# A change to a kernel

A Trainium2 kernel in raw Bass. Each change is traced through the code before it is run; then its result is given, and at the end why.

## The inputs

From the reference program:

~~~python
D_MODEL = 1024
BATCH = 1
SEQ = 1024
DEPTH = 1
ATT_HEADS = 8
ATT_HEAD_DIM = 64
ATT_WIDTH = ATT_HEADS * ATT_HEAD_DIM
Q_BLOCK = 128
FORGET_BIAS_CENTER = 2.0
GM_GROUPS = 4
GM_GROUP_DIM = 128
GM_WIDTH = GM_GROUPS * GM_GROUP_DIM
GM_CHUNK = 128
PEER_HEADS = 8
PEER_KEY_DIM = 256
PEER_HALF = PEER_KEY_DIM // 2
N_KEYS = 128
N_EXPERTS = N_KEYS * N_KEYS
PEER_TOPK = 16
PEER_TOK_BLOCK = 128
IN_COLS = 3 * ATT_WIDTH + ATT_HEADS + 2 * GM_WIDTH + 2 * D_MODEL
SPLIT_POINTS = (ATT_WIDTH, 2 * ATT_WIDTH, 3 * ATT_WIDTH, 3 * ATT_WIDTH + ATT_HEADS,
                3 * ATT_WIDTH + ATT_HEADS + 2 * GM_WIDTH,
                3 * ATT_WIDTH + ATT_HEADS + 2 * GM_WIDTH + D_MODEL)
EPS = 1e-6
kernel_name = "fox_gmlp_peer_adaln_hybrid"
_drawn_inputs = setup_inputs
def setup_inputs(seed: int = 0) -> dict:
    key = jax.random.key(seed)
    ks = jax.random.split(key, 20)
    nrm = jax.random.normal
    L, D = DEPTH, D_MODEL
    return {
        "x": nrm(ks[0], (BATCH, SEQ, D), jnp.float32),
        "c": nrm(ks[1], (BATCH, D), jnp.float32),
        "w_mod": nrm(ks[2], (L, D, 6 * D), jnp.float32) * (0.5 * D ** -0.5),
        "b_mod": nrm(ks[3], (L, 6 * D), jnp.float32) * 0.02,
        "norm1_g": 1.0 + 0.05 * nrm(ks[4], (L, D), jnp.float32),
        "w_in": nrm(ks[5], (L, D, IN_COLS), jnp.float32) * D ** -0.5,
        "b_forget": FORGET_BIAS_CENTER + 0.5 * nrm(ks[6], (L, ATT_HEADS), jnp.float32),
        "ln_v_g": 1.0 + 0.05 * nrm(ks[7], (L, GM_WIDTH), jnp.float32),
        "w_spatial": nrm(ks[8], (L, GM_GROUPS, GM_CHUNK, GM_CHUNK), jnp.float32) * GM_CHUNK ** -0.5,
        "b_spatial": 1.0 + 0.1 * nrm(ks[9], (L, GM_GROUPS, GM_CHUNK), jnp.float32),
        "w_branch_a": nrm(ks[10], (L, ATT_WIDTH, D), jnp.float32) * ATT_WIDTH ** -0.5,
        "w_branch_b": nrm(ks[11], (L, GM_WIDTH, D), jnp.float32) * GM_WIDTH ** -0.5,
        "w_out": nrm(ks[12], (L, D, D), jnp.float32) * D ** -0.5,
        "norm2_g": 1.0 + 0.05 * nrm(ks[13], (L, D), jnp.float32),
        "w_query": nrm(ks[14], (L, D, PEER_HEADS * PEER_KEY_DIM), jnp.float32) * D ** -0.5,
        "sub_keys": nrm(ks[15], (L, PEER_HEADS, 2, N_KEYS, PEER_HALF), jnp.float32) * PEER_HALF ** -0.5,
        "expert_u": nrm(ks[16], (L, N_EXPERTS, D), jnp.float32) * D ** -0.5,
        "expert_v": nrm(ks[17], (L, N_EXPERTS, D), jnp.float32) * PEER_HEADS ** -0.5,
        "final_g": 1.0 + 0.05 * nrm(ks[18], (D,), jnp.float32),
    }
def setup_inputs(seed=0):
    import zlib
    import numpy as np
    out = dict(_drawn_inputs(seed))
    spreads = {}
    factors = {'b_mod': 3.358,
     'norm1_g': 4.522,
     'b_forget': 2.716,
     'ln_v_g': 8.0,
     'b_spatial': 4.318,
     'norm2_g': 14.066}
    for name, (base, spread) in spreads.items():
        noise = np.random.default_rng([zlib.crc32(name.encode()), seed]).standard_normal(out[name].shape)
        drawn = base * np.exp(spread * noise) if base else spread * noise
        out[name] = __import__('jax').numpy.asarray(drawn.astype(out[name].dtype))
    for name, factor in factors.items():
        out[name] = (out[name] * factor).astype(out[name].dtype)
    return out
~~~

## The kernel

This version passes the check below. Parts that the changes do not touch are left out, as marked.

~~~python
from contextlib import ExitStack
import concourse.bass as bass
from concourse import mybir
F32 = mybir.dt.float32
F32R = mybir.dt.float32r
BF16 = mybir.dt.bfloat16
F16 = mybir.dt.float16
U32 = mybir.dt.uint32
ALU = mybir.AluOpType
ACT = mybir.ActivationFunctionType
AX = mybir.AxisListType
P = 128
D = 1024
SEQ = 1024
KD = D // P
TT = SEQ // P
HALF = 512
NH, DH = 8, 64
AW = NH * DH
GG, GD = 4, 128
GW = GG * GD
PH, TOPK, NKEYS = 8, 16, 128
PHALF = 128
NEXP = NKEYS * NKEYS
EPS = 1e-6
CW = 256
COL_K, COL_V, COL_F = AW, 2 * AW, 3 * AW
# ... lines 28 to 34 stand in the diff
LOWEST = -3.0e38
KB = 1024
BASE = 20992
KEEP = 16512
class Core:
    def __init__(self, nc, ctx):
        self.nc, self.ctx, self.kept = nc, ctx, KEEP
        self.psum = ctx.enter_context(nc.psum_tensor("psum", [P, 8, HALF], F32))
        self.early, self.early_sems = ExitStack(), []
        self.bank = [self.psum[:, n, :] for n in range(8)]
    def sem(self, name, lasting=False):
        early = self.early if not lasting else None
        s = (early or self.ctx).enter_context(self.nc.semaphore(name))
        if early:
            self.early_sems.append(s)
        return s
# ... lines 51 to 58 left out
    def sems(self, name, n, lasting=False):
        return [self.sem(f"{name}{k}", lasting) for k in range(n)]
# ... lines 61 to 68 left out
    def at(self, name, kb, shape, dt=F32):
        return self.nc.alloc_sbuf_tensor_at(name, shape, dt, offset=BASE + int(kb * KB))
    def dram(self, name, shape, dt=F32):
        return self.nc.dram_tensor(name, shape, dt, kind="Internal").ap()
# ... lines 73 to 78 left out
class Halves:
    def __init__(self, core, name, kb_hi, kb_lo, shape):
        self.hi = core.at(name + "_hi", kb_hi, shape, F32R)
        self.lo = core.at(name + "_lo", kb_lo, shape, F32R)
def passes(w, x):
    return ((w.lo, x.hi), (w.hi, x.lo), (w.hi, x.hi))
class WeightRing:
    FREE = 4
    def __init__(self, core, tag, kb, kb_halves=None):
# ... lines 88 to 93 left out
        self.products = core.sem(f"{tag}_products")
        self.evicted = core.sem(f"{tag}_evicted")
    def load(self, sp, s, i, parts, ahead=False):
# ... lines 97 to 102 left out
    def split_hi(self, nc, act, s, i, unit, parts=1):
        act.wait_ge(self.loaded[s], (i + 1) * 16 * parts)
        act.wait_ge(self.products, unit + 1)
        nc.scalar.activation(self.halves[s].hi[:], self.raw[s][:], ACT.Copy).then_inc(self.hi_done[s], 1)
    def split_lo(self, unit_of, eng, s, i, unit):
        eng.wait_ge(self.hi_done[s], i + 2)
        eng.wait_ge(self.products, unit + 1)
        unit_of.tensor_tensor(self.halves[s].lo[:], self.raw[s][:], self.halves[s].hi[:].bitcast(F32),
                                ALU.subtract).then_inc(self.lo_done[s], 1)
# ... lines 112 to 116 left out
    def channels_unit(self, nc, pe, bank, s, nb, x, half, unit, kbs=range(KD), xk=0):
# ... lines 118 to 128 left out
def split(nc, hi, lo, src):
    nc.vector.tensor_copy(hi, src)
    nc.vector.drain()
    return nc.vector.tensor_tensor(lo, src, hi.bitcast(F32), ALU.subtract)
class ModProduct:
    def __init__(self, core, t, tag, kb, bank, kb_row, parts):
        self.t, self.bank = t, [core.bank[bank + s] for s in range(2)]
        self.row = core.at(f"{tag}_row", kb_row, [1, parts * D])
        self.row_done, self.turned = core.sem(f"{tag}_row_done"), core.sem(f"{tag}_turned")
# ... lines 138 to 141 left out
    def load(self, sp, w_mod, first, n, before=0):
# ... lines 143 to 150 left out
    def multiply(self, nc, pe, n, before=0):
# ... lines 152 to 159 left out
    def turn(self, nc, pe, out, n):
# ... lines 161 to 163 left out
        last.then_inc(self.turned, 1)
    def evict(self, nc, act, n, before=0):
# ... lines 166 to 168 left out
        with act.Fori(0, n) as i:
            for s in range(2):
                act.wait_ge(self.multiplied[s], i + (before + 2))
                nc.scalar.activation(self.row[0:1, bass.ds(i * D + (before * D + s * HALF), HALF)], self.bank[s][0:1, :],
                                     ACT.Copy).then_inc(self.evicted[s], 1)
def finish_mod(nc, dve, t, columns, a, b, g, first, end, scale, shift):
    cols = slice(first * KD, end * KD)
# ... lines 176 to 181 left out
class Norm:
    def __init__(self, core, tag, kb_xn, kb_tmp, xs):
# ... lines 184 to 187 left out
        self.ss_done, self.ms_done, self.root_done, self.xn_done, self.turned, self.affine, self.halved, self.saved = (
            core.sem(f"{tag}_{n}") for n in ("ss_done", "ms_done", "root_done", "xn_done", "turned", "affine", "halved", "saved"))
# ... lines 190 to 199 left out
    def scale(self, nc, dve):
        dve.wait_ge(self.ss_done, 1)
        nc.vector.tensor_scalar(self.ss[:], self.ss[:], 1.0 / D, EPS, ALU.mult, ALU.add).then_inc(self.ms_done, 1)
# ... lines 203 to 205 left out
        for t in range(TT):
            nc.vector.tensor_scalar(self.xn[:, t, :], self.xs[:, t, :], self.rstd[:, t:t + 1], None, ALU.mult).then_inc(self.xn_done, 1)
def prepare(nc, core, t, x, c, w_mod, b_mod, norm1_g, norm2_g, ln_v_g, b_forget, norm):
    rows = core.at("pr_rows", 0, [P, P])
# ... lines 210 to 216 left out
    with nc.Block() as block:
        @block.sync
        def _(sp):
            one = lambda v: v.rearrange("a (k p) -> (a k) p", p=P)
# ... lines 221 to 272 left out
def normalise(nc, core, norm, a, b, ident, h, ahead, scaled=False, save=None):
    xn, tmp = norm.xn, norm.tmp
    turned, affine, halved, xn_done = norm.turned, norm.affine, norm.halved, norm.xn_done
    units = [(k, half) for k in range(KD) for half in range(2)]
    with nc.Block() as block:
# ... lines 278 to 285 left out
        def _(act):
            if not scaled:
                norm.square(nc, act)
            for n, (k, half) in enumerate(units):
# ... lines 290 to 292 left out
                nc.scalar.activation(tmp[n % 4][:], core.bank[n % 4][:], ACT.Identity, bias=b[:, k:k + 1],
                                     scale=a[:, k:k + 1]).then_inc(affine, 1)
# ... lines 295 to 312 left out
def project(nc, core, t, ring, w_in, h, u_t, gv, v):
    staged = [core.at(f"pj_staged{k}", 160 + 2 * k, [P, HALF]) for k in range(4)]
    stored, staged_free = core.sems("pj_stored", 4, lasting=True), core.sem("pj_staged_free")
# ... lines 316 to 319 left out
    placed, pair, unit = [], 0, 0
    for kind, n, col, per in groups:
        placed.append((kind, n, col, per, pair, unit))
        pair, unit = pair + n, unit + 2 * n * per
    def stage_uses(kind):
        return {"qk": 0, "gate": 4, "f": 12}[kind]
    with nc.Block() as block:
# ... lines 327 to 389 left out
        def _(pool):
            pool.sem_inc(staged_free, 1)
            for kind, n, col, per, pair, unit in placed:
                if kind not in ("qk", "gate"):
                    continue
                to = t.qk_dram if kind == "qk" else t.gate_dram
# ... lines 396 to 409 left out
def gmlp(nc, core, t, w_mod, w_spatial, b_spatial, u_t, gv, y):
# ... lines 411 to 414 left out
    vn = core.at("gm_vn", 120, [P, TT, GW])
# ... lines 416 to 419 left out
    turned, var_done, root_done, wt_done, vn_done, mixed, read = (
        core.sem(f"gm_{n}") for n in ("turned", "var_done", "root_done", "wt_done", "vn_done", "mixed", "read"))
    nz_done, ln_done, cum_done, stored = (core.sem(f"gm_{n}") for n in ("nz_done", "ln_done", "cum_done", "stored"))
# ... lines 423 to 426 left out
    with nc.Block() as block:
# ... lines 428 to 454 left out
        def _(dve):
# ... lines 456 to 485 left out
            for n, (g, half) in enumerate(units):
                dve.wait_ge(mixed, n + 1)
                x = tmp[n % 2][:]
                to = slice(half * HALF, (half + 1) * HALF)
# ... lines 490 to 523 left out
def attention(nc, core, t, v, y, ahead):
    PRIME = 4
# ... lines 526 to 534 left out
    scored, logits, shifted, exped, turned, copied_a, copied_v, summed, normed = (
        core.sem(f"at_{n}") for n in ("scored", "logits", "shifted", "exped", "turned", "copied_a", "copied_v",
                                      "summed", "normed"))
    y_turned, y_hi, vh_in = core.sem("at_y_turned"), core.sem("at_y_hi"), core.sems("at_vh_in", 2)
    vh = [core.at(f"at_vh{s}", 169 + 2 * s, [P, TT, DH]) for s in range(2)]
    NU = 2 * TT
# ... lines 541 to 558 left out
    with nc.Block() as block:
# ... lines 560 to 599 left out
            def weigh(i, u):
                s, qt = u // TT, u % TT
                pe.wait_ge(copied_a, i * NU + (u + 1 + PRIME))
                pe.wait_ge(copied_v, i * late(NU) + (late(u + 1) + PRIME))
                pe.wait_ge(normed, i * NU + (u - 1 + PRIME))
                if qt == 0:
                    pe.wait_ge(vh_in[s], (i + 1) * 16)
                for kt in range(qt + 1):
                    last = nc.tensor.matmul(core.bank[6 + u % 2][:, 0:DH], prob_t[u % 2][:, kt, :],
                                            vh[s][:, kt, :], start=kt == 0, stop=kt == qt)
                last.then_inc(summed, 1)
# ... lines 611 to 621 left out
        def _(dve):
# ... lines 623 to 626 left out
            def shift(i, u):
# ... lines 628 to 636 left out
                nc.vector.tensor_tensor_reduce(out=logit[u % 2][:, 0:n], in0=ps[:, 0:n], in1=decay[s][:, 0:n], scale=1.0,
                                               scalar=LOWEST, op0=ALU.add, op1=ALU.max,
                                               accum_out=mx[:, u % 4:u % 4 + 1]).then_inc(logits, 1)
# ... lines 640 to 657 left out
            for n in range(8):
                to = slice((n % 2) * HALF, (n % 2 + 1) * HALF)
# ... lines 660 to 663 left out
        def _(act):
            act.sem_inc(exped, PRIME)
            act.sem_inc(copied_a, PRIME)
            def exp(i, u):
# ... lines 668 to 671 left out
                nc.scalar.activation(prob[u % 4][:, 0:n], logit[u % 2][:, 0:n], ACT.Exp, bias=neg[:, u % 4:u % 4 + 1],
                                     scale=DH ** -0.5, accum_out=total[:, u % 4:u % 4 + 1]).then_inc(exped, 1)
# ... lines 674 to 680 left out
            for n in range(8):
                to = slice((n % 2) * HALF, (n % 2 + 1) * HALF)
# ... lines 683 to 686 left out
def merge(nc, core, t, ring, w_a, w_b, y, m, ahead):
    gate = [core.at(f"mg_gate{b}", 160 + 8 * b, [P, 2, SEQ]) for b in range(2)]
    part = [core.at(f"mg_part{k}", 192 + 2 * k, [P, HALF]) for k in range(4)]
    gate_in, gate_used = core.sems("mg_gate_in", 2), core.sem("mg_gate_used")
    NPAIR, U = D // (2 * CW), 8
    gates = t.gate_dram.rearrange("(a n) t -> n a t", a=2)
    with nc.Block() as block:
        @block.sync
        def _(sp):
            for i in (0, 1):
                for s in range(2):
                    cols = slice((2 * i + s) * CW, (2 * i + s + 1) * CW)
# ... lines 699 to 722 left out
        def _(dve):
            dve.sem_inc(ring.evicted, 4)
            dve.sem_inc(gate_used, 4)
            with dve.Fori(0, NPAIR) as i:
                for s in range(2):
                    for j in range(U):
                        b, half, side = j // 4, j // 2 % 2, j % 2
                        to = slice(half * HALF, (half + 1) * HALF)
# ... lines 731 to 743 left out
        def _(pe):
            pe.sem_inc(ring.products, ring.FREE + 1)
            with pe.Fori(0, NPAIR) as i:
                for s in range(2):
                    ring.ready(pe, s, i)
                    for j in range(U):
                        b, half, side = j // 4, j // 2 % 2, j % 2
                        ring.channels_unit(nc, pe, core.bank[j % 4], s, b, y, half, i * 2 * U + (s * U + j),
                                           kbs=range(4 * side, 4 * side + 4))
def residual(nc, core, t, ring, x, w_out, m, xs):
# ... lines 754 to 757 left out
    with nc.Block() as block:
# ... lines 759 to 783 left out
        def _(dve):
            dve.sem_inc(ring.evicted, 4)
            dve.wait_ge(g_in, 16)
            with dve.Fori(0, NPAIR) as i:
                dve.wait_ge(x_in, i * 16 + 16)
                for s in range(2):
                    cols = bass.ds(i * 2 * CW + s * CW, CW)
# ... lines 791 to 804 left out
def retrieve(nc, core, t, ring, sk, sk_in, w_query, h, pick_i, pick_j, gate):
# ... lines 806 to 824 left out
    with nc.Block() as block:
# ... lines 826 to 924 left out
        def _(dve):
# ... lines 926 to 940 left out
            def search(h, s):
                dve.wait_ge(sc_copied, h * 4 + 8)
                nc.vector.memset(einv[:], 0.0)
                rows = [(tt, p) for tt in range(TT) for p in range(2)]
# ... lines 945 to 960 left out
            def locate(s):
# ... lines 962 to 967 left out
                nc.vector.tensor_tensor(best[:], best[:], esum[:].unsqueeze(2).to_broadcast([P, TT, TOPK]),
                                        ALU.subtract).then_inc(shifted, 1)
# ... lines 970 to 1016 left out
def scatter(nc, core, t, pick_i, pick_j, gate, g_row, g_gate):
    G, B = 16, t.WB
    NG = B // G
    it, jt = core.at("sc_it", 168, [P, SEQ], F16), core.at("sc_jt", 170, [P, SEQ], F16)
    gp = [core.at(f"sc_g{k}", 172 + 2 * k, [P, SEQ], F16) for k in range(2)]
    GATE_SCALE = 2.0 ** 15
# ... lines 1023 to 1025 left out
    hot_i, hot_g0, hot_g1 = ([core.at(f"sc_{n}{s}", places.pop(), [P, G // 2, NKEYS, 2], F16) for s in range(4)]
                             for n in ("hi", "hg", "hl"))
    hot_g = [hot_g0, hot_g1]
    w = [core.at(f"sc_w{s}", 32 * s, [P, NKEYS, B]) for s in range(2)]
    turned, copied, iota_done = (core.sem(f"sc_{n}") for n in ("turned", "copied", "iota_done"))
    hot_dve, placed, evicted = (core.sem(f"sc_{n}") for n in ("hot_dve", "placed", "evicted"))
    stored, w_free = core.sems("sc_stored", 2), core.sems("sc_w_free", 2)
    with nc.Block() as block:
# ... lines 1034 to 1039 left out
        def _(pe):
            for a, src in enumerate((pick_i, pick_j, gate)):
# ... lines 1042 to 1044 left out
                last.then_inc(turned, 1)
        @block.scalar
        def _(act):
            for a, dst in enumerate((it, jt)):
                act.wait_ge(turned, a + 1)
                nc.scalar.activation(dst[:], core.psum[:, 2 * a:2 * a + 2, :].rearrange("p b n -> p (b n)"), ACT.Copy)
        @block.vector
        def _(dve):
# ... lines 1053 to 1057 left out
            dve.wait_ge(turned, 3)
            left = core.psum[:, 4:6, :].rearrange("p b n -> p (b n)")
            nc.vector.tensor_scalar(gp[0][:], left, GATE_SCALE, None, ALU.mult)
            dve.drain()
            nc.vector.scalar_tensor_tensor(out=gp[1][:], in0=left, scalar=GATE_SCALE, in1=gp[0][:],
                                           op0=ALU.mult, op1=ALU.subtract)
    with nc.Block() as block:
        def pairs(v, i, g):
            return v[:, bass.ds(i * 2 * B + g * G, G)].rearrange("p (a b) -> p a b", b=2).unsqueeze(2).to_broadcast(
                [P, G // 2, NKEYS, 2])
        keys = iota[:].unsqueeze(1).to_broadcast([P, G // 2, NKEYS, 2])
        @block.vector
        def _(dve):
            with dve.Fori(0, DENSE // (2 * B)) as i:
                for g in range(2 * NG):
                    dve.wait_ge(placed, i * 2 * NG + (g + 1))
                    nc.vector.tensor_tensor(hot_j[g % 2][:], keys, pairs(jt, i, g), ALU.is_equal)
                    nc.vector.tensor_tensor(hot_i[g % 4][:], keys, pairs(it, i, g), ALU.is_equal)
                    dve.drain()
                    nc.vector.tensor_tensor(hot_g[0][g % 4][:], hot_j[g % 2][:], pairs(gp[0], i, g), ALU.mult)
                    nc.vector.tensor_tensor(hot_g[1][g % 4][:], hot_j[g % 2][:], pairs(gp[1], i, g),
                                            ALU.mult).then_inc(hot_dve, 1)
        @block.tensor
        def _(pe):
            pe.sem_inc(placed, 4)
            with pe.Fori(0, DENSE // (2 * B)) as i:
                for g in range(2 * NG):
                    pe.wait_ge(hot_dve, i * 2 * NG + (g + 1))
                    for q in range(G // 4):
                        pe.wait_ge(evicted, i * 2 * NG * 4 + (g * 4 + q + 1))
                        for tt in range(4):
# ... lines 1089 to 1095 stand in the diff
        @block.scalar
        def _(act):
            act.sem_inc(evicted, 8)
            with act.Fori(0, DENSE // (2 * B)) as i:
                for g in range(2 * NG):
                    s = g // NG
                    if g % NG == 0:
                        act.wait_ge(w_free[s], i + 1)
                    for q in range(G // 4):
                        act.wait_ge(copied, i * 2 * NG * 4 + (g * 4 + q + 1))
                        b0 = (g % NG) * G + q * 4
                        nc.scalar.activation(w[s][:, :, b0:b0 + 4], core.bank[(g * 4 + q) % 8].rearrange(
                            "p (t j) -> p j t", t=4), ACT.Copy,
                                             scale=1.0 / GATE_SCALE).then_inc(evicted, 1)
        @block.sync
        def _(sp):
            for s in range(2):
                sp.sem_inc(w_free[s], 1)
# ... lines 1114 to 1121 stand in the diff
    PRIME = 24
    NSTEP = NKEYS // 2
# ... lines 1124 to 1169 stand in the diff
            load_w(sp, 0, 0)
            load_u(sp, 0)
            load_w(sp, 1, 1)
            load_u(sp, 1)
            load_v(sp, 0)
            with sp.Fori(0, NSTEP // 2 - 1) as i:
                for s in range(2):
                    load_w(sp, i * 2 + (s + 2), s)
                    load_u(sp, i * 2 + (s + 2))
                    load_v(sp, i * 2 + (s + 1))
            load_v(sp, NSTEP - 1)
        @block.gpsimd
        def _(pool):
            u_all, v_all = expert_u[0], expert_v[0]
            def gather(all_rows, to, s, col, done):
# ... lines 1185 to 1215 stand in the diff
            pe.sem_inc(turned, PRIME)
            pe.sem_inc(hidden, PRIME)
            pe.sem_inc(summed, PRIME)
            def turn(c, q):
                if q == 0:
                    pe.wait_ge(un_in, c * 16 + 16)
                pe.wait_ge(u_lo, c * 4 + (q - 1 + PRIME))
                for k in range(4):
                    kb = (q % 2) * 4 + k
                    last = nc.tensor.transpose(core.bank[q % 2][:, k * P:(k + 1) * P], un[:, q // 2, kb * P:(kb + 1) * P], t.ident[:])
                last.then_inc(turned, 1)
            def hide(c):
                pe.wait_ge(u_hi, c * 4 + (4 + PRIME))
                pe.wait_ge(u_lo, c * 4 + (4 + PRIME))
                for n in range(4):
                    e, half = n // 2, n % 2
                    pe.wait_ge(gelued, c * 4 + (n - 1 + PRIME))
                    ops = [(ut(a, e, k), b[:, k, half * HD:(half + 1) * HD])
                           for a, b in ((h.lo, h.hi), (h.hi, h.lo), (h.hi, h.hi)) for k in range(KD)]
                    for m, (lhsT, rhs) in enumerate(ops):
                        last = nc.tensor.matmul(core.bank[2 + n % 2][:, 0:HD], lhsT, rhs, start=m == 0, stop=m == len(ops) - 1)
                    last.then_inc(hidden, 1)
            def share(c, s, turning):
                pe.wait_ge(c_lo, c * 4 + (4 + PRIME))
                pe.wait_ge(v_hi, c + (1 + PRIME))
                pe.wait_ge(v_lo, c + (1 + PRIME))
                for n in range(NU):
                    tt, dh = n // 2, n % 2
                    if turning and n in TURNS:
                        turn(c + 2, TURNS.index(n))
                    pe.wait_ge(added, c * NU + (n - 3 + PRIME))
                    ops = [(a[:, e, tt * P:(tt + 1) * P], b[:, e, dh * HALF:(dh + 1) * HALF]) for a, b in passes(ch[s], vh) for e in range(2)]
# ... lines 1248 to 1266 stand in the diff
                    share(i * 2 + s, s, True)
            hide(NSTEP - 1)
            share(NSTEP - 2, 0, False)
            share(NSTEP - 1, 1, False)
        @block.scalar
        def _(act):
# ... lines 1273 to 1278 stand in the diff
                    nc.scalar.activation(ut(h.hi, q // 2, (q % 2) * 4, 4), core.bank[q % 2].rearrange("p (k n) -> p k n", k=4),
                                         ACT.Copy).then_inc(u_hi, 1)
            def split_v(c):
# ... lines 1282 to 1321 stand in the diff
            def split_u(c, q):
                dve.wait_ge(u_hi, c * 4 + (q + 1 + PRIME))
                nc.vector.tensor_tensor(ut(h.lo, q // 2, (q % 2) * 4, 4), core.bank[q % 2].rearrange("p (k n) -> p k n", k=4),
                                        ut(h.hi, q // 2, (q % 2) * 4, 4).bitcast(F32), ALU.subtract).then_inc(u_lo, 1)
            def split_v(c):
                dve.wait_ge(v_hi, c + (1 + PRIME))
# ... lines 1328 to 1366 stand in the diff
                        split_u(c + 2, TURNS.index(n))
# ... lines 1368 to 1393 stand in the diff
    squares = core.at("fi_squares", 104, [P, D])
    ss, root, inv = (core.at(f"fi_s{k}", 108 + k / 8, [P, TT]) for k in range(3))
    x_in, g_in = core.sems("fi_x_in", 4), core.sems("fi_g_in", 2)
    scaled, summed, squared, averaged, rooted, normed, stored = (
        core.sem(f"fi_{n}") for n in ("scaled", "summed", "squared", "averaged", "rooted", "normed", "stored"))
    with nc.Block() as block:
        @block.sync
        def _(sp):
            sp.dma_start(g2[:], t.gate_rows[1:2, :].to_broadcast([P, D])).then_inc(g_in[0], 16)
# ... lines 1403 to 1405 left out
            sp.dma_start(fg[:], final_g.rearrange("(a d) -> a d", a=1).to_broadcast([P, D])).then_inc(g_in[1], 16)
            for c in range(TT):
                sp.wait_ge(normed, c + 1)
                sp.dma_start(out[0, c * P:(c + 1) * P, :], xs[:, c, :]).then_inc(stored, 16)
            sp.wait_ge(stored, TT * 16)
        @block.gpsimd
        def _(pool):
            pool.wait_ge(g_in[0], 16)
            for c in range(1, TT, 2):
                nc.gpsimd.tensor_tensor(acc[:, c, :], acc[:, c, :], g2[:], ALU.mult).then_inc(scaled, 1)
        @block.vector
        def _(dve):
            dve.wait_ge(g_in[0], 16)
            def total(c):
                if c % 2:
                    dve.wait_ge(scaled, c // 2 + 1)
                else:
                    nc.vector.tensor_tensor(acc[:, c, :], acc[:, c, :], g2[:], ALU.mult)
                    dve.drain()
                dve.wait_ge(x_in[c // 2], 16)
                nc.vector.tensor_tensor(xs[:, c, :], xs[:, c, :], acc[:, c, :], ALU.add).then_inc(summed, 1)
            def average(c):
                dve.wait_ge(squared, c + 1)
                nc.vector.tensor_scalar(ss[:, c:c + 1], ss[:, c:c + 1], 1.0 / D, EPS, ALU.mult, ALU.add).then_inc(averaged, 1)
            def norm(c):
# ... lines 1431 to 1435 left out
                nc.vector.scalar_tensor_tensor(out=xs[:, c, :], in0=xs[:, c, :], scalar=inv[:, c:c + 1], in1=fg[:],
                                               op0=ALU.mult, op1=ALU.mult).then_inc(normed, 1)
# ... lines 1438 to 1445 left out
        def _(act):
            for c in range(TT + 1):
                if c < TT:
                    act.wait_ge(summed, c + 1)
# ... lines 1450 to 1456 left out
def decoder_layer(nc, x, c, w_mod, b_mod, norm1_g, w_in, b_forget, ln_v_g, w_spatial, b_spatial, w_branch_a, w_branch_b,
          w_out, norm2_g, w_query, sub_keys, expert_u, expert_v, final_g, out):
    with ExitStack() as ctx:
        core = Core(nc, ctx)
# ... lines 1461 to 1464 left out
        t.cols, t.b_forget = core.keep("cols", [P, 80]), core.keep("b_forget_col", [P, 1])
# ... lines 1466 to 1480 left out
        normalise(nc, core, norm1, t.a1, t.b1, t.ident, h1, project_ahead, scaled=True)
# ... lines 1482 to 1484 left out
        project(nc, core, t, ring, w_in, h1, u_t, gv, v)
        core.end_early()
        y = Halves(core, "y", 0, 32, [P, KD, SEQ])
        t.decay_dram = core.dram("decay_dram", [NH, SEQ])
        gmlp(nc, core, t, w_mod, w_spatial, b_spatial, u_t, gv, y)
        ring_m = WeightRing(core, "mg", 176, 128)
        def merge_ahead(sp):
            for s in range(2):
                ring_m.load(sp, s, 0, [(4 * n, w[0, :, s * CW:(s + 1) * CW]) for n, w in enumerate((w_branch_a, w_branch_b))],
                            ahead=True)
        attention(nc, core, t, v, y, merge_ahead)
        m = Halves(core, "m", 64, 96, [P, KD, SEQ])
# ... lines 1497 to 1500 left out
        xs = core.at("xs2", 0, [P, TT, D])
        residual(nc, core, t, ring_r, x[0], w_out, m, xs)
        t.x2_dram = core.dram("x2_dram", [SEQ, D])
        h2 = Halves(core, "h2", 64, 96, [P, KD, SEQ])
        ring_q = WeightRing(core, "rt", 32, 0)
        sk, sk_in = core.at("rt_sk", 56, [P, 2 * PH, PHALF]), core.sem("rt_sk_in")
        def retrieve_ahead(sp):
            for n in range(2):
                sp.dma_start(sk[:, n * PH:(n + 1) * PH, :], sub_keys[0, n * PH // 2:(n + 1) * PH // 2].rearrange(
                    "h p k d -> k (h p) d")).then_inc(sk_in, 16)
            for s in range(2):
                ring_q.load(sp, s, 0, [(0, w_query[0, :, s * CW:(s + 1) * CW])], ahead=True)
        normalise(nc, core, Norm(core, "n2", 128, 160, xs), t.a2, t.b2, t.ident, h2, retrieve_ahead, save=t.x2_dram)
# ... lines 1514 to 1521 stand in the diff
        finish(nc, core, t, final_g, acc, out)
_INS = ["x", "c", "w_mod", "b_mod", "norm1_g", "w_in", "b_forget", "ln_v_g", "w_spatial", "b_spatial", "w_branch_a",
        "w_branch_b", "w_out", "norm2_g", "w_query", "sub_keys", "expert_u", "expert_v", "final_g"]
def kernel(**inputs):
    import numpy as np
    import concourse.bacc as bacc
    from concourse.bass_utils import run_bass_kernel_spmd
# ... lines 1529 to 1534 left out
    out = nc.dram_tensor("out_dram", (1, SEQ, D), F32, kind="ExternalOutput").ap()
# ... lines 1536 to 1538 left out
~~~

## The check

Each version is built for the chip and then run in the instruction-level simulator with its race detector on. The run must end, and the outputs must be finite and agree with the reference within bounds. A version can fail by a data race, a semaphore race, a deadlock, NaN or inf, wrong values, a read of memory that it has not written, or a refusal by the build. The simulator fills memory that was never written with NaN and refuses most reads of bytes that still belong to an earlier tile.

## Change 1, to the kernel above

~~~diff
--- before.py
+++ after.py
@@ -28,7 +28,7 @@
 COL_U = 3 * AW + NH
 COL_GV = COL_U + GW
 COL_GATE = COL_U + 2 * GW
-GATHERED = 2
+GATHERED = 3
 DENSE = SEQ - GATHERED * P
 HD = DENSE // 2
 NEG = -1e30
@@ -1089,7 +1089,7 @@
                             pair, one = (q * 4 + tt) // 2, tt % 2
                             for k in range(2):
                                 last = nc.tensor.matmul(core.bank[(g * 4 + q) % 8][:, tt * P:(tt + 1) * P],
-                                                        hot_i[g % 4][:, pair, :, one], hot_g[1 - k][g % 4][:, pair, :, one],
+                                                        hot_g[1 - k][g % 4][:, pair, :, one], hot_i[g % 4][:, pair, :, one],
                                                         start=k == 0, stop=k == 1)
                         last.then_inc(copied, 1)
                     last = pe.drain().then_inc(placed, 1)
@@ -1114,8 +1114,8 @@
             with sp.Fori(0, DENSE // (2 * B)) as i:
                 for s in range(2):
                     sp.wait_ge(evicted, i * 2 * NG * 4 + ((s + 1) * NG * 4 + 8))
-                    sp.dma_start(t.w_dram[bass.ds(i * 2 + s, 1)].rearrange("b i n -> i (b n)"),
-                                 w[s][:].rearrange("p j t -> p (j t)")).then_inc(stored[s], 16)
+                    sp.dma_start(t.w_dram[:, :, bass.ds(i * 2 + s, 1), :].rearrange("c j b n -> j c (b n)"),
+                                 w[s][:].rearrange("p (c e) t -> p c (e t)", e=2)).then_inc(stored[s], 16)
                     sp.wait_ge(stored[s], (i + 1) * 16)
                     sp.sem_inc(w_free[s], 1)
 def experts(nc, core, t, expert_u, expert_v, h, acc, g_row, g_gate):
@@ -1124,46 +1124,46 @@
     NB = DENSE // t.WB
     NU = 2 * (DENSE // P)
     ROWS = 2 * GATHERED
-    TURNS = (1,4,7,10)
-    un = core.at("ex_un", 144, [P, 2, D])
-    vn = core.at("ex_vn", 168, [P, 2, D])
-    vh = Halves(core, "ex_v", 152, 160, [P, 2, D])
-    w = [core.at(f"ex_w{s}", 176 + 6 * s, [P, NB, 2 * t.WB]) for s in range(2)]
-    act_out = [core.at(f"ex_g{s}", 188 + 1.5 * s, [P, HD]) for s in range(2)]
-    ch = [Halves(core, f"ex_c{s}", 32 + 12 * s, 38 + 12 * s, [P, 2, DENSE]) for s in range(2)]
-    h_rows = core.at("ex_h_rows", 191, [P, GATHERED, D])
+    SLOTS = 2 * ROWS
+    TURNS = (1, 3, 5, 7)
+    un = core.at("ex_un", 164, [P, 2, D])
+    vn = core.at("ex_vn", 188, [P, 2, D])
+    vh = Halves(core, "ex_v", 172, 180, [P, 2, D])
+    w = [core.at(f"ex_w{s}", 52 + 5 * s, [P, NB, 2 * t.WB]) for s in range(2)]
+    act_out = [core.at(f"ex_g{s}", 196 + 1.25 * s, [P, HD]) for s in range(2)]
+    ch = [Halves(core, f"ex_c{s}", 32 + 10 * s, 37 + 10 * s, [P, 2, DENSE]) for s in range(2)]
+    h_rows = core.at("ex_h_rows", 152, [P, GATHERED, D])
     u_row = [core.at(f"ex_u_row{k}", 128 + 4 * k, [P, D]) for k in range(3)]
-    v_row = [core.at(f"ex_v_row{k}", (140, 56, 60)[k], [P, D]) for k in range(3)]
-    row = [core.at(f"ex_row{s}", 199 + s / 16, [P, 2 * ROWS], U32) for s in range(3)]
-    dot, act_dot, coef, junk = (core.at(f"ex_{n}", 199.5 + k / 4, [P, ROWS]) for k, n in
-                                enumerate(("dot", "act_dot", "coef", "junk")))
-    carry = core.at("ex_carry", 200.5, [P, 2 * ROWS])
-    u_rows = expert_u[0].rearrange("(i j) d -> i (j d)", j=NKEYS)
-    v_rows = expert_v[0].rearrange("(i j) d -> i (j d)", j=NKEYS)
-    w_rows = t.w_dram.rearrange("b i n -> i b n")
+    v_row = [core.at(f"ex_v_row{k}", 140 + 4 * k, [P, D]) for k in range(3)]
+    row = [core.at(f"ex_row{s}", 62 + s / 16, [P, 2 * ROWS], U32) for s in range(3)]
+    dot, act_dot, coef = (core.at(f"ex_{n}", 62.25 + k / 16, [P, ROWS]) for k, n in enumerate(("dot", "act_dot", "coef")))
+    carry = core.at("ex_carry", 62.5, [P, SLOTS])
+    u_rows = expert_u[0].rearrange("(i j) d -> j i d", j=NKEYS)
+    v_rows = expert_v[0].rearrange("(i j) d -> j i d", j=NKEYS)
+    gates = g_gate[:].rearrange("p n g -> p (n g)")
     un_in, vn_in, w_in = core.sem("ex_un_in"), core.sem("ex_vn_in"), core.sems("ex_w_in", 2)
     u_row_in, v_row_in = core.sems("ex_u_row_in", 3), core.sems("ex_v_row_in", 3)
-    turned, u_hi, u_lo, v_hi, v_lo, hidden, gelued, c_lo, summed, added = (
-        core.sem(f"ex_{n}") for n in ("turned", "u_hi", "u_lo", "v_hi", "v_lo", "hidden", "gelued", "c_lo",
+    turned, u_hi, u_lo, v_hi, v_lo, hidden, gelued, weighed, c_hi, c_lo, summed, added = (
+        core.sem(f"ex_{n}") for n in ("turned", "u_hi", "u_lo", "v_hi", "v_lo", "hidden", "gelued", "weighed", "c_hi", "c_lo",
                                       "summed", "added"))
     h_turned, h_copied, row_used, dotted, dot_gelued = (
         core.sem(f"ex_{n}") for n in ("h_turned", "h_copied", "row_used", "dotted", "dot_gelued"))
-    WCOLS = 2 * t.WB
     def rows_in(c, k):
-        return c * 32 + 16 * (k // 3 + 1) if k % 3 == 0 else c * 16 + 16
+        return c * 32 + 16 * (k // 3 + 1)
     def ut(hh, e, k, n=1):
         at = slice(DENSE + e * P, DENSE + (e + 1) * P)
         return hh[:, k, at] if n == 1 else hh[:, k:k + n, at]
     def load_u(sp, c):
         sp.wait_ge(turned, c * 4 + PRIME)
-        sp.dma_start(un[:].rearrange("p e d -> p (e d)"), u_rows[:, bass.ds(c * 2 * D, 2 * D)]).then_inc(un_in, 16)
+        sp.dma_start(un[:], u_rows[:, bass.ds(c * 2, 2), :]).then_inc(un_in, 16)
     def load_v(sp, c):
         sp.wait_ge(v_hi, c + PRIME)
         sp.wait_ge(v_lo, c + PRIME)
-        sp.dma_start(vn[:].rearrange("p e d -> p (e d)"), v_rows[:, bass.ds(c * 2 * D, 2 * D)]).then_inc(vn_in, 16)
+        sp.dma_start(vn[:], v_rows[:, bass.ds(c * 2, 2), :]).then_inc(vn_in, 16)
     def load_w(sp, c, s):
         sp.wait_ge(c_lo, c * 4 + (PRIME - 4))
-        sp.dma_start(w[s][:], w_rows[:, :, bass.ds(c * WCOLS, WCOLS)]).then_inc(w_in[s], 16)
+        sp.dma_start(w[s][:].rearrange("p b n -> p (b n)"),
+                     t.w_dram[bass.ds(c, 1)].rearrange("c j b n -> j (c b n)")).then_inc(w_in[s], 16)
     with nc.Block() as block:
         @block.sync
         def _(sp):
@@ -1185,31 +1185,33 @@
                 nc.gpsimd.indirect_dma_start(to[:], None, all_rows, bass.IndirectOffsetOnAxis(row[s][:, col:col + 1], 0)).then_inc(done, 16)
             def carry_wait(n):
                 nc.gpsimd.tensor_tensor(carry[:, n:n + 1], g_gate[:, 0, 0:1], g_gate[:, 0, 0:1], ALU.mult)
+            def indices(c, s, n):
+                nc.gpsimd.tensor_copy(row[s][:, 0:n], g_rows[:, bass.ds(c * ROWS, n)])
+                pool.drain()
+            def refill(c, s, slot, all_rows, to, col, done):
+                pool.wait_ge(row_used, c * SLOTS + slot)
+                carry_wait(slot - 1)
+                if slot == 1:
+                    indices(c, s, ROWS if isinstance(c, int) else 2 * ROWS)
+                gather(all_rows, to[col % 3], s, col, done[col % 3])
             def rows(c, s, last=False):
-                jobs = [(4 * a + 1 + n, array, to[k % ROWS % 3], done[k % ROWS % 3], k)
-                        for a, (array, to, done) in enumerate(((u_all, u_row, u_row_in), (v_all, v_row, v_row_in)))
-                        for n, k in enumerate((3, ROWS + 1, ROWS + 2, ROWS))]
-                if last:
-                    jobs = [jobs[0], jobs[4]]
-                for n, (used, array, to, done, col) in enumerate(jobs):
-                    pool.wait_ge(row_used, c * 8 + used)
-                    carry_wait(n)
-                    if n == 0:
-                        cols = ROWS if last else 2 * ROWS
-                        nc.gpsimd.tensor_copy(row[s][:, 0:cols], g_rows[:, bass.ds(c * ROWS, cols)])
-                        pool.drain()
-                    gather(array, to, s, col, done)
+                for k in range(3):
+                    refill(c, s, 2 * k + 1, u_all, u_row, 3 + k, u_row_in)
+                    refill(c, s, 2 * k + 2, v_all, v_row, k, v_row_in)
+                for k in range(3):
+                    if not last:
+                        refill(c, s, 2 * k + 7, u_all, u_row, ROWS + k, u_row_in)
+                    refill(c, s, 2 * k + 8, v_all, v_row, 3 + k, v_row_in)
             g_rows = g_row[:].rearrange("p n g -> p (n g)")
             nc.gpsimd.tensor_copy(row[2][:, 0:ROWS], g_rows[:, 0:ROWS])
             pool.drain()
             for k in range(3):
                 gather(u_all, u_row[k], 2, k, u_row_in[k])
-            for k in range(3):
-                gather(v_all, v_row[k], 2, k, v_row_in[k])
             with pool.Fori(0, NSTEP // 2 - 1) as i:
                 for s in range(2):
                     rows(i * 2 + s, s)
-            rows(NSTEP - 2, 0)
+            with pool.Fori(NSTEP - 2, NSTEP - 1) as c:
+                rows(c, 0)
             rows(NSTEP - 1, 1, last=True)
         @block.tensor
         def _(pe):
@@ -1248,19 +1250,19 @@
                     for m, (lhsT, rhs) in enumerate(ops):
                         last = nc.tensor.matmul(core.bank[4 + n % 4], lhsT, rhs, start=m == 0, stop=m == len(ops) - 1)
                     last.then_inc(summed, 1)
-            for n in range(4):
+            for n in range(2 * GATHERED):
                 tile, k0 = DENSE // P + n // 2, (n % 2) * 4
                 for k in range(4):
                     for a, hh in enumerate((h.lo, h.hi)):
-                        last = nc.tensor.matmul(core.bank[4 + n][:, k * P:(k + 1) * P],
+                        last = nc.tensor.matmul(core.bank[2 + n][:, k * P:(k + 1) * P],
                                                 hh[:, k0 + k, tile * P:(tile + 1) * P].bitcast(F32), t.ident[:], start=a == 0, stop=a == 1)
                 last.then_inc(h_turned, 1)
             for q in range(4):
                 turn(0, q)
+            pe.wait_ge(h_copied, 1)
             hide(0)
             for q in range(4):
                 turn(1, q)
-            pe.wait_ge(h_copied, 1)
             with pe.Fori(0, NSTEP // 2 - 1) as i:
                 for s in range(2):
                     hide(i * 2 + (s + 1))
@@ -1273,6 +1275,7 @@
             act.sem_inc(u_hi, PRIME)
             act.sem_inc(v_hi, PRIME)
             act.sem_inc(gelued, PRIME)
+            act.sem_inc(c_hi, PRIME)
             def split_u(c):
                 for q in range(4):
                     act.wait_ge(turned, c * 4 + (q + 1 + PRIME))
@@ -1282,40 +1285,48 @@
                 act.wait_ge(vn_in, c * 16 + 16)
                 act.wait_ge(summed, c * NU + PRIME)
                 nc.scalar.activation(vh.hi[:], vn[:], ACT.Copy).then_inc(v_hi, 1)
-            def gelu(c, rows=None):
+            def gelu(c, s):
                 for n in range(4):
+                    e, half = n // 2, n % 2
                     act.wait_ge(hidden, c * 4 + (n + 1 + PRIME))
                     act.wait_ge(c_lo, c * 4 + (n - 1 + PRIME))
                     nc.scalar.activation(act_out[n % 2][:], core.bank[2 + n % 2][:, 0:HD], ACT.Gelu_apprx_tanh).then_inc(gelued, 1)
-                    if rows is not None and n >= 2:
-                        gelu_dots(rows, n - 2)
-            def gelu_dots(c, pair):
-                act.wait_ge(dotted, c * ROWS + (2 * pair + 2))
-                to = slice(2 * pair, 2 * pair + 2)
+                    act.wait_ge(weighed, c * 4 + (n + 1 + PRIME))
+                    if n == 0:
+                        act.wait_ge(summed, c * NU + (PRIME - NU))
+                    nc.scalar.activation(ch[s].hi[:, e, half * HD:(half + 1) * HD], act_out[n % 2][:], ACT.Copy).then_inc(c_hi, 1)
+            def gelu_dots(c, part):
+                act.wait_ge(dotted, c * 2 + (part + 1))
+                to = slice(3 * part, 3 * part + 3)
                 nc.scalar.activation(act_dot[:, to], dot[:, to], ACT.Gelu_apprx_tanh).then_inc(dot_gelued, 1)
-            for n in range(4):
+            for n in range(2 * GATHERED):
                 act.wait_ge(h_turned, n + 1)
-                nc.scalar.activation(h_rows[:, n // 2, (n % 2) * HALF:(n % 2 + 1) * HALF], core.bank[4 + n], ACT.Copy)
+                nc.scalar.activation(h_rows[:, n // 2, (n % 2) * HALF:(n % 2 + 1) * HALF], core.bank[2 + n], ACT.Copy)
             act.drain().then_inc(h_copied, 1)
             split_u(0)
-            gelu(0)
+            gelu(0, 0)
             split_u(1)
+            split_v(0)
+            gelu(1, 1)
             with act.Fori(0, NSTEP // 2 - 1) as i:
                 for s in range(2):
-                    split_v(i * 2 + s)
-                    gelu(i * 2 + (s + 1), rows=i * 2 + s)
+                    gelu_dots(i * 2 + s, 0)
                     split_u(i * 2 + (s + 2))
-            split_v(NSTEP - 2)
-            gelu(NSTEP - 1, rows=NSTEP - 2)
+                    split_v(i * 2 + (s + 1))
+                    gelu_dots(i * 2 + s, 1)
+                    gelu(i * 2 + (s + 2), s)
+            gelu_dots(NSTEP - 2, 0)
             split_v(NSTEP - 1)
-            for pair in range(2):
-                gelu_dots(NSTEP - 1, pair)
+            gelu_dots(NSTEP - 2, 1)
+            for part in range(2):
+                gelu_dots(NSTEP - 1, part)
         @block.vector
         def _(dve):
             dve.sem_inc(u_lo, PRIME)
             dve.sem_inc(v_lo, PRIME)
             dve.sem_inc(c_lo, PRIME)
             dve.sem_inc(added, PRIME)
+            dve.sem_inc(weighed, PRIME)
             nc.vector.memset(acc[:].rearrange("p t d -> p (t d)"), 0.0)
             dve.wait_ge(h_copied, 1)
             dve.drain()
@@ -1328,39 +1339,38 @@
                 nc.vector.tensor_tensor(vh.lo[:], vn[:], vh.hi[:].bitcast(F32), ALU.subtract).then_inc(v_lo, 1)
             def row_dot(c, k):
                 dve.wait_ge(u_row_in[k % 3], rows_in(c, k))
-                nc.vector.memset(junk[:, k:k + 1], 0.0)
-                nc.vector.tensor_tensor_reduce(out=u_row[k % 3][:], in0=u_row[k % 3][:], in1=h_rows[:, k % 2, :], scale=1.0,
-                                               scalar=0.0, op0=ALU.mult, op1=ALU.add, accum_out=dot[:, k:k + 1])
-                dve.drain().then_inc(row_used, 1)
-                dve.sem_inc(dotted, 1)
+                nc.vector.tensor_tensor_reduce(out=u_row[k % 3][:], in0=u_row[k % 3][:], in1=h_rows[:, k % 3, :], scale=1.0,
+                                               scalar=0.0, op0=ALU.mult, op1=ALU.add, accum_out=dot[:, k:k + 1]).then_inc(row_used, 1)
+                if k % 3 == 2:
+                    dve.drain().then_inc(dotted, 1)
             def row_add(c, k):
-                if k % 2 == 0:
-                    dve.wait_ge(dot_gelued, c * 2 + (k // 2 + 1))
-                    nc.vector.tensor_tensor(coef[:, k:k + 2], act_dot[:, k:k + 2],
-                                            g_gate[:].rearrange("p n g -> p (n g)")[:, bass.ds(c * ROWS + k, 2)], ALU.mult)
+                if k % 3 == 0:
+                    dve.wait_ge(dot_gelued, c * 2 + (k // 3 + 1))
+                    nc.vector.tensor_tensor(coef[:, k:k + 3], act_dot[:, k:k + 3], gates[:, bass.ds(c * ROWS + k, 3)], ALU.mult)
                     dve.drain()
-                to = acc[:, DENSE // P + k % 2, :]
+                to = acc[:, DENSE // P + k % 3, :]
                 dve.wait_ge(v_row_in[k % 3], rows_in(c, k))
                 nc.vector.scalar_tensor_tensor(out=to, in0=v_row[k % 3][:], scalar=coef[:, k:k + 1], in1=to,
                                                op0=ALU.mult, op1=ALU.add).then_inc(row_used, 1)
-            def early_rows(c, n):
-                for k in {0: (0, 1), 1: (2,), 2: (3,)}.get(n, ()):
-                    row_dot(c, k)
-                if n == 3:
-                    for k in range(2):
-                        row_add(c, k)
-            def weigh(c, s, use, rows=None):
+            def weigh(c, s, use, dots=None, adds=None):
                 dve.wait_ge(w_in[s], use * 16 + 16)
                 for n in range(4):
                     e, half = n // 2, n % 2
+                    to = slice(half * HD, (half + 1) * HD)
                     x = act_out[n % 2][:].rearrange("p (b t) -> p b t", t=t.WB)
                     dve.wait_ge(gelued, c * 4 + (n + 1 + PRIME))
-                    nc.vector.tensor_tensor(x, x, w[s][:, half * NB // 2:(half + 1) * NB // 2, e * t.WB:(e + 1) * t.WB], ALU.mult)
-                    dve.drain()
-                    to = slice(half * HD, (half + 1) * HD)
-                    split(nc, ch[s].hi[:, e, to], ch[s].lo[:, e, to], act_out[n % 2][:]).then_inc(c_lo, 1)
-                    if rows is not None:
-                        early_rows(rows, n)
+                    nc.vector.tensor_tensor(x, x, w[s][:, half * NB // 2:(half + 1) * NB // 2, e * t.WB:(e + 1) * t.WB],
+                                            ALU.mult).then_inc(weighed, 1)
+                    if dots is not None and n < 3:
+                        row_dot(dots, n)
+                    dve.wait_ge(c_hi, c * 4 + (n + 1 + PRIME))
+                    nc.vector.tensor_tensor(ch[s].lo[:, e, to], act_out[n % 2][:], ch[s].hi[:, e, to].bitcast(F32),
+                                            ALU.subtract).then_inc(c_lo, 1)
+                    if n < 3:
+                        if adds is not None:
+                            row_add(adds, 3 + n)
+                        elif dots is not None:
+                            dve.sem_inc(row_used, 1)
             def add(c, turning):
                 for n in range(NU):
                     if turning and n in TURNS:
@@ -1368,26 +1378,31 @@
                     to = acc[:, n // 2, (n % 2) * HALF:(n % 2 + 1) * HALF]
                     dve.wait_ge(summed, c * NU + (n + 1 + PRIME))
                     nc.vector.tensor_tensor(to, core.bank[4 + n % 4], to, ALU.add).then_inc(added, 1)
-                    if n in (5, 10):
-                        row_add(c, 2 if n == 5 else 3)
+                    if n % 3 == 0 and n < 9:
+                        row_dot(c, 3 + n // 3)
+                    if n % 3 == 2:
+                        row_add(c, n // 3)
                 dve.drain()
             for q in range(4):
                 split_u(0, q)
             weigh(0, 0, 0)
             for q in range(4):
                 split_u(1, q)
+            split_v(0)
+            weigh(1, 1, 0, dots=0)
             with dve.Fori(0, NSTEP // 2 - 1) as i:
                 for s in range(2):
-                    split_v(i * 2 + s)
-                    weigh(i * 2 + (s + 1), 1 - s, i + s, rows=i * 2 + s)
                     add(i * 2 + s, True)
-            split_v(NSTEP - 2)
-            weigh(NSTEP - 1, 1, NSTEP // 2 - 1, rows=NSTEP - 2)
+                    split_v(i * 2 + (s + 1))
+                    weigh(i * 2 + (s + 2), s, i + 1, dots=i * 2 + (s + 1), adds=i * 2 + s)
             add(NSTEP - 2, False)
             split_v(NSTEP - 1)
-            for n in range(4):
-                early_rows(NSTEP - 1, n)
+            for k in range(3):
+                row_dot(NSTEP - 1, k)
+                row_add(NSTEP - 2, 3 + k)
             add(NSTEP - 1, False)
+            for k in range(3):
+                row_add(NSTEP - 1, 3 + k)
 def finish(nc, core, t, final_g, acc, out):
     xs = core.at("fi_xs", 64, [P, TT, D])
     g2, fg = core.at("fi_g2", 96, [P, D]), core.at("fi_fg", 100, [P, D])
@@ -1514,8 +1529,8 @@
         pick_i, pick_j, gate = (core.at(f"pick{k}", 184 + 4 * k, [P, TT, P]) for k in range(3))
         retrieve(nc, core, t, ring_q, sk, sk_in, w_query, h2, pick_i, pick_j, gate)
         t.WB = 64
-        t.w_dram = core.dram("w_dram", [DENSE // t.WB, P, NKEYS * t.WB])
-        g_row, g_gate = core.at("g_row", 201, [P, P, GATHERED], U32), core.at("g_gate", 202, [P, P, GATHERED])
+        t.w_dram = core.dram("w_dram", [NKEYS // 2, P, DENSE // t.WB, 2 * t.WB])
+        g_row, g_gate = core.at("g_row", 200, [P, P, GATHERED], U32), core.at("g_gate", 201.5, [P, P, GATHERED])
         scatter(nc, core, t, pick_i, pick_j, gate, g_row, g_gate)
         acc = core.at("acc", 0, [P, TT, D])
         experts(nc, core, t, expert_u, expert_v, h2, acc, g_row, g_gate)
~~~

### Trace

1. The hunks in order.
 - `GATHERED` 2→3: DENSE 640, HD 320, NB 10, NU 10, ROWS 6, SLOTS 12, NSTEP 64.
 - Scatter matmul: operands swapped.
 - Scatter store: new `w_dram` view.
 - Experts: tiles moved, `junk` removed, `weighed` and `c_hi` added, `u_rows`/`v_rows`/`load_w` re-indexed.
 - Pool: `refill`/`rows` by slot number.
 - PE: `h_turned` over banks 2..7, `h_copied` wait moved.
 - Act: writes `ch.hi`, new order.
 - DVE: row work re-placed, `dve.sem_inc(row_used, 1)` added, drains removed.
 - `w_dram`, `g_row`, `g_gate`: reshaped and moved.

2. Space in KB from BASE: acc 0-32, `ch` 32-52 (2·640·4 = 5 KB each), `w` 52-62, `row` from 62 (48 B at 64 B pitch), `dot`/`act_dot`/`coef` 62.25-62.44, `carry` 62.5, h2 64-128, `u_row` 128-140, `v_row` 140-152, `h_rows` 152-164, `un` 164-172, `vh` 172-188, `vn` 188-196, `act_out` 196-198.5, `g_row` 200-201.5, `g_gate` 201.5-203. Nothing overlaps. The end is 20992 + 207872 = 228864 bytes, below 229376, and 203 KB was already the old end of `g_gate`. Scatter's hidden tile places cannot be compared with 200 KB.

3. Do the gates still meet the right expert? The swapped matmul gives out[j, i], so `w[s]` holds partition j, free i, token. The store splits i = 2c+e and writes (e t) into the last 128 columns. `load_w` reads chunk c as j by (b n). `u_rows` is "j i d" at i = 2c+e, and `weigh` takes columns `e * t.WB`. All three agree. The store is 5 trips of 2 blocks of 64, which is 640 tokens.

4. PSUM: `h_turned` fills banks 2..7 while `turn(0, q)` uses 0 and 1. `hide(0)` writes bank 2, and `pe.wait_ge(h_copied, 1)` now stands before it. `share` comes later still. Each 128-column group in a bank finishes before the next one starts, so the bit clearing harms nothing.

5. `ch[s].hi` reuse: for chunk c, Act waits `summed` ≥ 10c+14, which is the end of `share(c-2)`. DVE's `.lo` write follows `c_hi`. `act_out` is multiplied, signalled by `weighed`, copied by Act, then subtracted after `c_hi`; Gelu n waits `c_lo` ≥ 4c+n+23, the release by n-2. The same-engine read of the product is therefore ordered through Act. `w[s]` is released at 4c+20, the last `c_lo` of c-2.

6. Can the new order deadlock? First trip: Act runs gelu(0), split_u(1), split_v(0), gelu(1). PE runs hide(0), turn(1), hide(1), share(0). Turns sit at n = 1, 3, 5, 7. turn(2,2) at n=5 waits `u_lo` 33, which DVE gives in add n=1. turn(2,3) at n=7 waits 34, given at n=3. `added` lags by three, so no cycle forms. Act's split_v(1) waits `summed` 34, reached at the end of share(0); gelu_dots(0,1) needs the dot at add n=6. Last trip: gelu(63) pairs with hide(63) after PE's loop, and split_v(63) waits for share(62). The queues advance.

7. Row slots: chunk 0 increments `row_used` by dot0, filler, dot1, filler, dot2, filler (1..6), then dot3, add0, dot4, add1, dot5, add2 (7..12). Chunk 1 puts dot(1,k) at 13, 15, 17 and add(0,3+k) at 14, 16, 18. Pool's refills at 2k+1, 2k+2, 2k+7, 2k+8 match the intended buffers. `rows_in` = 32c + 16(k//3+1) matches two gathers per buffer per chunk. The last chunk copies columns 378..383 of 384. Numbers agree, provided the increments occur in that order.

8. Do they? In `weigh(1, 1, 0, dots=0)` the sequence at n=0 is the product with `.then_inc(weighed, 1)`, then `row_dot(0,0)` whose reduce carries `.then_inc(row_used, 1)`, then `dve.wait_ge(c_hi, ...)`, the subtract, and `dve.sem_inc(row_used, 1)`. The reduce increments on completion. The filler is a separate sequencer operation. On the PSUM page the Trainium skill says the sequencer waits only for earlier instructions to be dispatched, so such an increment can fire while they are still in flight.

9. Does the `c_hi` wait close this? `c_hi` needs only `weighed`, produced by the instruction before the reduce. Act's copy of 320 elements does not depend on the reduce of 1024 elements. The wait can pass while the reduce runs, and the subtract can be queued behind it. FIFO order of the two engine instructions does not hold back the filler. For k=0 and k=1 there is no drain; only k=2 has `dve.drain().then_inc(dotted, 1)`.

10. Consequence: Pool's first `refill` waits `row_used` ≥ 1 and gathers column 3 into `u_row[0]`. The filler alone can meet that wait while `row_dot(0,0)` is still reading `u_row[0]` and writing its product there. At n=1 the same holds: value 3 may come from the second filler, freeing `u_row[1]` early. Later chunks use `row_add`'s completion increment instead, so the fault is confined to the prologue.

11. Remaining state: `dot` part 0 is rewritten only after DVE has waited `dot_gelued` in row_add(c,0), and part 1 after row_add(c,3). `coef` is drained before use. Accumulation into acc tiles 5..7 has a coefficient drain between passes. Index buffer `row[s]` is rewritten at slot 1 of c, after the consumers of c-2's gathers. Dropping `junk` loses no reader, and `accum_out` takes `scalar=0.0` as its start.

12. Layout, slot counts and queue order hold. The outstanding fault is `row_used`, fed by completion increments and by an undrained sequencer increment on the same engine, so the wait for 1 (and for 3) can be met by the wrong one. The forecast is a semaphore race, with the overwrite of `u_row` as its data side. It would pass only if the simulator makes `sem_inc` follow completion of earlier DVE work.

Verdict before the run: it fails with a semaphore race (chance of passing: 42 in 100).

### Result

The version failed with a semaphore race.

~~~text
SemaphoreRace: Pool (I-9106) waits for semaphore $124 ex_row_used >= 1, which can be met by DVE (I-11538) (incremented it to 1) and also by DVE (I-10648) (incremented it to 2): on hardware the wait may pass after either.
~~~

## Trying a fix

Steps 8 to 10 found this fault. The message's two DVE increments, to 1 and to 2, are the reduce's in `row_dot(0, 0)` and the filler `dve.sem_inc(row_used, 1)`; Pool's wait for `ex_row_used >= 1` is the first `refill`. The filler must follow the reduce's completion.

~~~diff
--- before.py
+++ after.py
@@ -1371,5 +1371,5 @@
                             row_add(adds, 3 + n)
                         elif dots is not None:
-                            dve.sem_inc(row_used, 1)
+                            dve.drain().then_inc(row_used, 1)
             def add(c, turning):
                 for n in range(NU):
~~~

The drain holds each filler increment until the preceding reduce has completed, and the next reduce is issued after that drain, so values 1 to 6 arrive in slot order. The drain waits on no other engine; the subtract before it has already passed `c_hi`, so no cycle is added, and the slot counts stay 12 per chunk. Later increments are completions of one FIFO engine. The remaining risk is a second fault in the moved tiles, whose scatter neighbours are unprinted, or in the new chunk order. Chance of passing: 82 in 100.

The patched version passed the check.

The run confirms that the drained filler clears the race and that no second fault stops the simulated run; the patched version was not run on a chip. It cures the fault. The failed run's message names the two DVE increments by number only, so it does not tell whether the reduce or the filler brought the count to 1; the race is the same either way. The patch gives up letting the queue run on past three prologue fillers. The third reduce already had `dve.drain().then_inc(dotted, 1)` behind it, so only the first two fillers needed the order. Draining in `row_dot`, as before the change, would be another place, but would reach every chunk.

## Why change 1 failed

The deciding rule is on the Trainium skill's PSUM page: the sequencer waits for earlier instructions to be dispatched, not completed, so its own increment may fire while they are in flight.

By that rule a chip could be harmed too (not run): the gather for column 3 could write `u_row[0]` while the reduce still reads and writes it. Before the change each `row_used` increment sat on a drain or on `row_add`'s own instruction.

The trace in hindsight. Steps 8 to 10 decided it and hold: completion increment against bare sequencer increment, the `c_hi` wait shown not to close the gap, and Pool's first wait worked out as 1. Step 7's tally holds as well, on the condition about order that it set itself.

Step 2 left scatter's unseen tile places open; the run of the patched version named no fault there. Step 12's doubt, whether the simulator makes `sem_inc` follow earlier DVE work, is settled by the message: it takes that order as not given. Step 10's wait for 3 is not named by the message, and the patched version drains that filler too.

To carry over. When a change pads a slot count with a bare `sem_inc` on a semaphore that the same engine's instructions also raise on completion, check that a drain, or a wait on the previous producer itself, stands before the padding, or that the padding is ordered after the wait that it could otherwise meet early; a wait that implies neither does not order it.
